# A change to a kernel

A Trainium2 kernel in raw Bass. Each change is traced through the code before it is run; then its result is given, and at the end why.

## The inputs

From the reference program:

~~~python
D_MODEL = 1024
BATCH = 1
SEQ = 256
DEPTH = 2
N_MIXERS = 4
ALPHA = (2 * DEPTH) ** 0.25
BETA = (8 * DEPTH) ** -0.25
LN_EPS = 1e-5
ML_HEADS = 4
ML_DV = D_MODEL // ML_HEADS
ML_DK = ML_DV // 2
ML_CHUNK = 64
ML_IN = 2 * ML_HEADS * ML_DK + 2 * D_MODEL + 4 * ML_HEADS
GLA_HEADS = 4
GLA_DK = D_MODEL // 2 // GLA_HEADS
GLA_DV = D_MODEL // GLA_HEADS
GLA_RANK = 16
GLA_TAU = 16.0
GLA_CHUNK = 32
GLA_IN = 2 * GLA_HEADS * GLA_DK + 2 * D_MODEL + 2 * GLA_RANK
LRU_WIDTH = D_MODEL
LRU_BLOCKS = 4
LRU_BW = LRU_WIDTH // LRU_BLOCKS
CONV_WIDTH = 4
LRU_C = 8.0
LRU_IN = 2 * LRU_WIDTH
MLA_HEADS = 8
MLA_NOPE = 128
MLA_ROPE = 64
MLA_DV = 128
MLA_Q_RANK = 384
MLA_KV_RANK = 256
MLA_IN = MLA_Q_RANK + MLA_KV_RANK + MLA_ROPE
ROPE_THETA = 10000.0
Q_BLOCK = 128
N_EXPERTS = 16
EXPERT_FF = 1024
CAPACITY_FACTOR = 2
N_MLSTM = (DEPTH - 0 + N_MIXERS - 1) // N_MIXERS
N_GLA = (DEPTH - 1 + N_MIXERS - 1) // N_MIXERS
N_LRU = (DEPTH - 2 + N_MIXERS - 1) // N_MIXERS
DEPTH_2 = 1
def setup_inputs(seed=0):
    out = dict(first_inputs(seed))
    for name, value in second_inputs(seed + 1).items():
        if name != "x":
            out[name + "_2"] = value
    return out
def setup_inputs(seed=0):
    import zlib
    import numpy as np
    out = dict(_drawn_inputs(seed))
    spreads = {}
    factors = {'mlstm_norm_g': 8.0,
     'gla_gate_b': 5.401,
     'gla_norm_g': 8.0,
     'attn_norm_2': 7.44,
     'ffn_norm_2': 3.907,
     'conv_b_2': 3.917,
     'final_norm_2': 2.865}
    for name, (base, spread) in spreads.items():
        noise = np.random.default_rng([zlib.crc32(name.encode()), seed]).standard_normal(out[name].shape)
        drawn = base * np.exp(spread * noise) if base else spread * noise
        out[name] = __import__('jax').numpy.asarray(drawn.astype(out[name].dtype))
    for name, factor in factors.items():
        out[name] = (out[name] * factor).astype(out[name].dtype)
    return out
~~~

## The kernel

This version passes the check below. Parts that the changes do not touch are left out, as marked.

~~~python
import math
from contextlib import ExitStack
import numpy as np
import concourse.bass as bass
from concourse import mybir
ALU = mybir.AluOpType
ACT = mybir.ActivationFunctionType
AX = mybir.AxisListType
F32 = mybir.dt.float32
U8 = mybir.dt.uint8
P = 128
S = 256
TT = S // P
D = 1024
KC = D // P
DEPTH = 2
ALPHA = (2 * DEPTH) ** 0.25
LN_EPS = 1e-5
RMS_EPS = 1e-6
BIG = 1e30
H = 4
DK = 128
DV = 256
VW = DV + 1
GLA_TAU = 16.0
RANK = 16
E = 16
CAP = 2 * S // E
EG = P // CAP
NG = E // EG
AH = 16
AD = 64
BUCKETS = 32
MAXDIST = 128
FF = 2816
FB = FF // P
UPT = FF // S
SLOTS = 9
TILE = 4096
TPE = 6
T_MLSTM = 0
T_MOE = [8, 112]
T_GLA = 104
T_QKV = 208
T_WO = 214
T_UP = 216
T_DOWN = T_UP + UPT
N_DOWN = (FB + 3) // 4
LEVELS = [64, 32, 16, 8, 4, 2, 1]
WROW = 3 * P
ROOM = 9392
ROOM_SLOTS = 2
ROOM_FREE = [T_MLSTM + 5, T_GLA + 5]
T_ONCE = [base + SLOTS + ROOM_SLOTS for base in T_MOE]
ONCE = SLOTS + ROOM_SLOTS
def ring_plan():
    slots, before = [], []
    last = {s: None for s in range(SLOTS)}
    for n in range(T_DOWN + N_DOWN):
        layer = next((i for i, base in enumerate(T_MOE) if base <= n < base + E * TPE), None)
        def freed(s):
            if s < SLOTS:
                return -1 if last[s] is None else last[s]
            had = last.get((layer, s))
            return ROOM_FREE[layer] + 0.5 if had is None else had
# ... lines 66 to 73 left out
        last[key] = n
    return slots, before
SLOT_OF, TILE_BEFORE = ring_plan()
def constants():
# ... lines 78 to 80 left out
    after = np.where(i[:, None] > i[None, :], BIG, 0).astype(np.float32)
    before = np.where(i[:, None] < i[None, :], BIG, 0).astype(np.float32)
    slots = np.tile(np.arange(1, CAP + 1, dtype=np.float32), (P, 1))
# ... lines 84 to 90 left out
    half = BUCKETS // 2
# ... lines 92 to 97 left out
def build(nc, t, out):
    with ExitStack() as ctx:
        build_in(nc, t, out, ctx)
def build_in(nc, t, out, ctx):
    def sem(name):
        return ctx.enter_context(nc.semaphore(name))
    def sbuf(name, cols, dt=F32):
        return ctx.enter_context(nc.sbuf_tensor(name, [P, cols], dt))
# ... lines 106 to 129 left out
    def rooms(*sizes):
        at, got = 0, []
        for n in sizes:
            got.append(room[:, at:at + n])
            at += n
        assert at <= ROOM, at
        return got
# ... lines 137 to 170 left out
    A = gb_t[:, :].rearrange("p (s h t) -> p s h t", s=TT, h=H)
# ... lines 172 to 175 left out
    ROUNDS, FIRST_ROUND = (4, 6), 8
# ... lines 177 to 211 left out
    CONV_ORDER = [0] + [i + 1 - j for i in range(1, UPT, 2) for j in range(2)]
    conv = conv_t.rearrange("p (b n s) -> p b n s", b=2, s=S)
    conv_cols = convw_t.rearrange("p (j n) -> p j n", j=4)
# ... lines 215 to 217 left out
    PAIRS = FB // 2
    spare = ring[:, SLOT_OF[T_UP + UPT - 1] * TILE:(SLOT_OF[T_UP + UPT - 1] + 1) * TILE]
    assert SLOT_OF[T_UP + UPT - 1] not in SLOT_OF[T_DOWN:]
    left_sums = {1: xT_t[:, 0:PAIRS * P], 2: spare[:, 0:PAIRS * P], 3: conv_t[:, 0:PAIRS * P],
                 4: spare[:, PAIRS * P:2 * PAIRS * P]}
    def left_block(tt, odd):
        return ffh[:, odd::2, tt * P:(tt + 1) * P]
    def left_sum(x):
        return left_sums[x].rearrange("p (n s) -> p n s", s=P)
    def right_block(i, odd, half):
        rows = min(4, FB - 4 * i)
        w = ring[:, SLOT_OF[T_DOWN + i] * TILE:SLOT_OF[T_DOWN + i] * TILE + rows * D]
        return w.rearrange("p (k n) -> p k n", k=rows)[:, odd::2, 512 * half:512 * (half + 1)]
    STEPS = (1, 2, 3, 6, 5, 7, 4)
    V_MLSTM, O_MLSTM, V_GLA, QK_GLA, O_GLA, V_ATT, Q_ATT, K_ATT, O_ATT = range(9)
    UPS = range(9, 9 + UPT // 2)
    T_BLOCK = (T_MLSTM + 2, T_MLSTM + 6, T_GLA, T_GLA + 2, T_GLA + 6, T_QKV, T_QKV + 2, T_QKV + 4, T_WO,
               *range(T_UP + 1, T_DOWN, 2))
    OUTPUTS, TURNED = (O_MLSTM, O_GLA, O_ATT), (QK_GLA, Q_ATT, K_ATT, *UPS)
    HALF = KC // 2
    BLOCK_BANKS = [{1: a, 2: b, 3: c, 6: a, 5: d, 7: a, 4: b} for a, b, c, d in (
        (0, 1, 2, 3), (4, 5, 6, 7), (0, 1, 2, 3), (2, 3, 0, 1), (4, 5, 6, 7), (4, 5, 6, 7), (0, 1, 2, 3), (4, 5, 6, 7),
        (4, 5, 6, 7), *(((0, 1, 2, 3) if u % 2 == 0 else (4, 5, 6, 7)) for u in UPS))]
    SUMS_OF = (0, 1, 2, 2, 3, 4, 4, 4, 5, *(6 for _ in UPS))
    sums_room = {2: gb_t[:, :], 4: room[:, 6144:6144 + 2048]}
    def tokens_block(tt, second):
        return xT[:, HALF * second:HALF * (second + 1), tt * P:(tt + 1) * P]
    def tokens_sum(u, x):
        r = sums_room.get(SUMS_OF[u], acc_t[:, :])
        return r[:, 512 * (x - 1):512 * x].rearrange("p (k s) -> p k s", s=P)
    def weight_block(u, second, columns):
        w = slot(T_BLOCK[u] + (1 - columns if u in OUTPUTS else columns)).rearrange("p (k n) -> p k n", k=KC)
        return w[:, HALF * second:HALF * (second + 1)]
    def product_done(eng, u, x, k=HALF - 1):
        if x == 4 or (x == 5 and u in OUTPUTS):
            eng.wait_ge(tile_used, T_BLOCK[u] + (1 if x == 5 else 2))
        else:
            counts = {1: 1, 2: 2, 3: 3 + k, 6: 7, 5: 8, 7: 8 if u in OUTPUTS else 9}
            eng.wait_ge(out_done, sum(8 if v in OUTPUTS else 9 for v in range(u)) + counts[x])
    PS = [ctx.enter_context(nc.psum_tensor(f"bank{i}", [P, 512], F32)) for i in range(8)]
    bias_dram = nc.dram_tensor("bias_rows_dram", (AH, WROW), F32, kind="Internal")
# ... lines 259 to 337 left out
    taps_done, conv_done, ff_silu, ff_ready = sem("taps_done"), sem("conv_done"), sem("ff_silu"), sem("ff_ready")
# ... lines 339 to 341 left out
    left_ready, down_step, sums_taken = sem("left_ready"), sem("down_step"), sem("sums_taken")
# ... lines 343 to 345 left out
    def slot(n):
        s = SLOT_OF[n]
        if s < SLOTS:
            return ring[:, s * TILE:(s + 1) * TILE]
        at = ROOM - (SLOTS + ROOM_SLOTS - s) * TILE
        return room[:, at:at + TILE]
    def tile_rows(n):
        if n in T_ONCE:
            return once_rows
        return [slot(n)[:, k * D:(k + 1) * D] for k in range(4)]
    def landings(n):
        twice = range(T_UP, T_DOWN)
        return 16 * sum(2 if m in twice else 1 for m in range(n + 1) if SLOT_OF[m] == SLOT_OF[n])
    def arrived(pe, n):
        pe.wait_ge(landed[SLOT_OF[n]], landings(n))
    class Chain:
        def __init__(self, eng, s):
            self.eng, self.s, self.n = eng, s, 0
        def link(self, ins):
            self.n += 1
            ins.then_inc(self.s, 1)
            self.eng.wait_ge(self.s, self.n)
    N_LEVELS = len(LEVELS) + 1
    def moved(ap, offset, *dims):
        return bass.AP(ap.tensor, ap.offset + offset, [ap.ap[0], *dims])
    def reversed_tiles(ap, n):
        return moved(ap, P - 1, [P, n], [-1, P])
    U_X0, U_Y0, U_M0, U_X1, U_Y1, U_M1, U_ATT, U_FFN, U_OUT = range(9)
    def tokens_count(use, tt):
        if use == U_ATT:
            return TT * (use - 1) + 2 * (tt + 1)
        return TT * (use - 1 + (use >= U_ATT)) + tt + 1
    def pieces_before(layer):
        return 4 * layer
    HEAD_NORMS, LAYER_NORMS, RMS_NORMS = (0, 3), (1, 2, 4, 5), (6, 7, 8)
    def root_count(n, tt):
        if n in (LAYER_NORMS[3], RMS_NORMS[0]):
            return TT * LAYER_NORMS[3] + 2 * tt + (1 if n == LAYER_NORMS[3] else 2)
        return TT * n + tt + 1
    def var_count(n, tt):
        return TT * n + tt + 1
    block = ctx.enter_context(nc.Block())
    @block.sync
    def _(sp):
        def free(n):
            if TILE_BEFORE[n] is not None:
                sp.wait_ge(tile_used, TILE_BEFORE[n] + 1)
                if TILE_BEFORE[n] in [T_BLOCK[u] for u in OUTPUTS]:
                    sp.wait_ge(weights_summed[4], HALF * (T_BLOCK.index(TILE_BEFORE[n]) + 1))
            elif SLOT_OF[n] >= SLOTS:
                sp.wait_ge(tokens_ready, tokens_count(U_Y0 if n < T_GLA else U_Y1, TT - 1))
        def load(n, src, dst=None):
            free(n)
            sp.dma_start(slot(n) if dst is None else dst, src).then_inc(landed[SLOT_OF[n]], 16)
        def columns(n, w, first, count):
            v = w.rearrange("(k p) n -> p k n", p=P)
            for j in range(count):
                load(n + j, v[:, :, first + 512 * j:first + 512 * (j + 1)],
                     slot(n + j).rearrange("p (k n) -> p k n", k=KC))
        def out_columns(n, w):
            v = w.rearrange("(k p) n -> p k n", p=P)
            for j in (1, 0):
                load(n + 1 - j, v[:, :, 512 * j:512 * (j + 1)], slot(n + 1 - j).rearrange("p (k n) -> p k n", k=KC))
        def experts(layer):
            ws = [t[w][layer].rearrange("e (p r k) n -> e r p (k n)", p=P, k=4)
                  for w in ("moe_w_gate", "moe_w_up", "moe_w_down")]
            for i in range(E * TPE):
                e, c = divmod(i, TPE)
                n, src = T_MOE[layer] + i, ws[c // 2][e, c % 2]
                if n in T_ONCE:
                    sp.wait_ge(logits_part, layer + 1)
                    sp.dma_start(gb_t[:, :], src[:, 0:2 * D]).then_inc(once_landed, 16)
                    for k in (2, 3):
                        sp.dma_start(once_rows[k], src[:, k * D:(k + 1) * D]).then_inc(once_landed, 16)
                elif i < E * TPE - 1:
                    load(n, src)
                else:
                    dst, src = (x.rearrange("p (k n) -> p k n", k=4) for x in (slot(n), src))
                    free(n)
                    sp.dma_start(dst[:, :, 0:512], src[:, :, 0:512]).then_inc(last_columns_landed, 16)
                    sp.dma_start(dst[:, :, 512:D], src[:, :, 512:D]).then_inc(landed[SLOT_OF[n]], 16)
        for tt in range(TT):
            sp.dma_start(x_tok[:, tt], t["x"][0, tt * P:(tt + 1) * P]).then_inc(x_landed[tt], 16)
# ... lines 429 to 477 left out
    def _(pool):
        def row(dst, src, s):
            pool.dma_start(dst, src.partition_broadcast(P)).then_inc(s, 16)
        def norm_rows(g, b):
            row(gain_row, g, rows_landed)
            row(bias_row, b, rows_landed)
# ... lines 484 to 499 left out
        def output_gate(layer, part):
            pool.wait_ge(piece_out, pieces_before(layer) + 2 + part)
            pool.wait_ge(gain_landed, 16 * (layer + 1))
            c = slice(512 * min(part, 1), 512 * min(part, 1) + 512)
            for i in (range(TT) if part == 0 else (part - 1,)):
                last = nc.gpsimd.tensor_tensor(gate[:, i, c], gate[:, i, c], ng_t[:, c], ALU.mult)
            last.then_inc(gate_ready, 1)
        def first_weight_sums(u):
            for j in range(2):
                arrived(pool, T_BLOCK[u] + j)
            for k in range(HALF):
                a, b = weight_block(u, 0, 1)[:, k], weight_block(u, 0, 0)[:, k]
                nc.gpsimd.tensor_tensor(a, a, b, ALU.subtract).then_inc(weights_summed[1], 1)
        def last_weight_sums(u):
            for x, second in ((3, 0), (4, 1)):
                for k in range(HALF):
                    product_done(pool, u, x - 2)
                    pool.wait_ge(weights_summed[2], HALF * u + k + 1)
                    a, b = weight_block(u, 1, 1)[:, k], weight_block(u, second, 0)[:, k]
                    nc.gpsimd.tensor_tensor(b, a, b, ALU.subtract).then_inc(weights_summed[x], 1)
        def moe_small(layer, u_moe):
            for tt in range(TT):
                pool.wait_ge(tokens_ready, tokens_count(u_moe, tt))
                nc.gpsimd.tensor_copy(x_perm[:, tt], x_tok[:, tt].rearrange("p (n k) -> p k n", k=KC)
                                      ).then_inc(perm_ready, 1)
            rows = [t["ln_g"][layer, 1], t["ln_b"][layer, 1], t["attn_norm_2"][0]]
            for i in range(ROUNDS[layer] // 2):
                pool.dma_start(norm_blocks[8 * i:8 * i + 8], rows[i].rearrange("(n p) -> n p", p=P)
                               ).then_inc(blocks_landed, 16)
# ... lines 529 to 554 left out
        HS = H * S
# ... lines 556 to 592 left out
        def bias_of(g):
            if g >= 2:
                pool.wait_ge(max_done, 4 * (g - 1))
            src = bass.AP(bias_dram, 4 * g * WROW, [[1, P], [WROW, 4], [1, S]])
            pool.dma_start(bias_flip[:, g % 2], src).then_inc(bias_landed[g % 2], 16)
        for g in range(2):
            bias_of(g)
# ... lines 600 to 612 left out
    def _(pe):
        mm = nc.tensor.matmul
        turn = nc.tensor.transpose
        def keep_busy(n, bank, left=consts[:, 0:P], right=consts[:, 0:S]):
            for _ in range(n):
                mm(bank[:, 0:right.shape[-1]], left, right, start=True, stop=True, skip_group_check=True)
        def turn_only(src, use, i):
            if use == U_X0:
                pe.wait_ge(x_landed[i], 16)
                pe.wait_ge(ident_landed, 16)
            else:
                pe.wait_ge(tokens_ready, tokens_count(use, i))
            for k in range(KC):
                if k == 4 and use in (U_Y0, U_Y1):
                    pe.wait_ge(heads_act, TT * (use == U_Y1) + i + 1)
                last = turn(PS[2 * i + k // 4][:, (k % 4) * P:(k % 4 + 1) * P], src[:, i, k * P:(k + 1) * P], ident)
                if k % 4 == 3:
                    last.then_inc(tr_done, 1)
        def turned_bank(use, b):
            if b < 3:
                pe.wait_ge(tr_act, 3 * use + b + 1)
            else:
                pe.wait_ge(tr_dve, use + 1)
        def turned_tile(use, i):
            pe.wait_ge(tr_act, 3 * use + 2 + i)
            if i == 1:
                pe.wait_ge(tr_dve, use + 1)
        def transposes(src, use, between=0):
            for i in range(TT):
                turn_only(src, use, i)
                if i == 0:
                    keep_busy(between, PS[3])
        def projected(i):
            pe.wait_ge(proj_act, i + 1)
            pe.wait_ge(proj_dve, i + 1)
        def piece(layer, n, p, bank, chunks=range(KC)):
            if p % 2 == 0 and chunks[0] == 0:
                arrived(pe, n)
# ... lines 651 to 661 left out
        def block_product(u, x):
            left, second, columns = {
                1: (tokens_block(0, 0), 0, 0), 2: (tokens_block(0, 1), 1, 0), 3: (tokens_sum(u, 4), 1, 1),
                6: (tokens_sum(u, 2), 1, 1), 5: (tokens_sum(u, 1), 0, 1), 7: (tokens_sum(u, 3), 0, 0),
                4: (tokens_block(1, 1), 1, 0)}[x]
            made = {4: 4, 5: 1, 6: 2, 7: 3}
            w = weight_block(u, second, columns)
            if x in (1, 2, 3):
                arrived(pe, T_BLOCK[u] + (1 - columns if u in OUTPUTS else columns))
            if x == 3:
                pe.wait_ge(blocks_summed, 4 * SUMS_OF[u] + 3)
            elif x == 6:
                pe.wait_ge(out_taken, 9 * u + 1)
            elif x == 7:
                pe.wait_ge(blocks_summed, 4 * SUMS_OF[u] + 4)
                pe.wait_ge(out_taken, 9 * u + 4)
            for k in range(HALF):
                if x in made:
                    pe.wait_ge(weights_summed[made[x]], HALF * u + k + 1)
                bank, first = PS[BLOCK_BANKS[u][x]], x not in (6, 7) and k == 0
                if u in TURNED:
                    for c in range(4):
                        last = mm(bank[:, c * P:(c + 1) * P], w[:, k, c * P:(c + 1) * P], left[:, k],
                                  start=(first and c == 0), stop=(k == HALF - 1), skip_group_check=True)
                else:
                    last = mm(bank[:, :], left[:, k], w[:, k], start=first, stop=(k == HALF - 1),
                              skip_group_check=True)
                if x == 3 or k == HALF - 1:
                    if x == 4:
                        last.then_inc(tile_used, 1 if u in OUTPUTS else 2)
                    else:
                        last.then_inc(tile_used if x == 5 and u in OUTPUTS else out_done, 1)
        def block_project(u, use=None, src=acc):
            if use is not None:
                turn_only(src, use, 0)
# ... lines 697 to 707 left out
        def mlstm():
# ... lines 709 to 722 left out
            pe.wait_ge(small_landed[1], 32)
            mm(PS[7][0:AH, 0:S], rel_T, dist_hot, start=True, stop=True).then_inc(relb_done, 1)
            pe.wait_ge(small_landed[0], 32)
            pe.wait_ge(gates_zero, 1)
# ... lines 727 to 776 left out
            def head_sums(h):
# ... lines 778 to 790 left out
                last.then_inc(num_done, 1)
            def gate_piece(p, first, last):
                if p >= 2 and first == 0:
                    pe.wait_ge(piece_out, p - 1)
                piece(0, T_MLSTM + 4 + p // 2, p, PS[5 + 2 * (p % 2)], range(first, last))
# ... lines 796 to 810 left out
        def gla():
# ... lines 812 to 840 left out
            for x in (3, 6, 5, 7, 4):
                block_product(QK_GLA, x)
            def fill(first, last):
                while first < last:
                    n, k = first // KC, first % KC
                    stop = min(KC, k + last - first)
                    if k == 0 and n >= 2:
                        pe.wait_ge(piece_out, pieces_before(1) + n - 1)
                    piece(1, T_GLA + 4 + n // 2, n, PS[n % 2], range(k, stop))
                    first += stop - k
# ... lines 851 to 886 left out
        def moe(layer, use):
# ... lines 888 to 917 left out
            def gather(g, quarter):
                for k in (2 * quarter, 2 * quarter + 1):
                    at = (2 * (quarter // 2) + k % 2) * P
                    for tt in range(TT):
                        last = mm(PS[quarter % 2][:, at:at + P], x_perm[:, tt, k, :],
                                  sels[g][:, tt], start=(tt == 0), stop=(tt == TT - 1))
                last.then_inc(xin_done, 1)
            for e in range(E):
                g, j = divmod(e, EG)
                n, m = n0 + e, m0 + g
                def tile(c):
                    if base + TPE * e + c in T_ONCE:
                        pe.wait_ge(once_landed, 48 * (layer + 1))
                    else:
                        arrived(pe, base + TPE * e + c)
                    return tile_rows(base + TPE * e + c)
                def up_products(c, r, bank):
                    if e == E - 1 and c == 2:
                        keep_busy(4, PS[0])
# ... lines 937 to 1009 left out
        def attention():
# ... lines 1011 to 1028 left out
            def turn_probs(h):
                pe.wait_ge(p_first, h + 1)
                if h >= 2:
                    pe.wait_ge(pt_copied[h % 2], h // 2)
                b, pr = PS[6 + h % 2], probs[:, h % 6]
                for c in range(3):
                    if c == 1:
                        pe.wait_ge(p_second, h + 1)
                    last = turn(b[:, c * P:(c + 1) * P], pr[:, c * P:(c + 1) * P], ident)
                last.then_inc(pt_done, 1)
            def values(pair):
# ... lines 1040 to 1043 left out
                for tt in range(TT):
                    for h in (2 * pair, 2 * pair + 1):
                        r = slice(AD * (h % 2), AD * (h % 2 + 1))
                        b, pT = PS[pair % 2], probsT[:, h % 2]
                        last = mm(b[r, tt * P:S], av[:, tt, h * AD:(h + 1) * AD],
                                  pT[:, 0:S] if tt == 0 else pT[:, S:S + P], start=(tt == 0), stop=(tt == 1),
                                  skip_group_check=True)
                        if tt == 1:
                            last.then_inc(o_done, 1)
# ... lines 1053 to 1059 left out
                turn_probs(2 * pair)
                turn_probs(2 * pair + 1)
            values(AH // 2 - 1)
            pe.wait_ge(o_copied, AH // 2)
            block_project(O_ATT)
        def ffn():
            turn_only(acc, U_FFN, 0)
            arrived(pe, T_UP)
            w = slot(T_UP).rearrange("p (k n) -> p k n", k=KC)
            for tt in range(TT):
                for c in range(4):
                    at = (c % 2) * S + tt * P
                    if (tt, c) == (0, 3):
                        turn_only(acc, U_FFN, 1)
                    for k in range(KC):
                        if c == 0 and k % 4 == 0:
                            turned_bank(U_FFN, 2 * tt + k // 4)
                        last = mm(PS[c // 2][:, at:at + P], w[:, k, c * P:(c + 1) * P], xT[:, k, tt * P:(tt + 1) * P],
                                  start=(k == 0), stop=(k == KC - 1), skip_group_check=True)
            last.then_inc(tile_used, 1)
            pe.wait_ge(small_landed[4], 64)
            for j in range(4):
                last = turn(PS[6][:, j * 2 * FB:(j + 1) * 2 * FB], conv_rows[:, j, :], ident[0:2 * FB, 0:2 * FB])
            last.then_inc(convT_done, 1)
            for u in UPS:
                for x in (1, 2, 3, 6, 5, 7, 4):
                    if (u, x) == (UPS[0], 3):
                        pe.wait_ge(convT_copied, 1)
                    elif (u, x) == (UPS[1], 1):
                        pe.wait_ge(conv_done, 1)
                    block_product(u, x)
            def product(x, left, odd, half, bank, first=True):
                made = {3: 4, 4: 2, 5: 1, 6: 2, 7: 3}
                for i in range(N_DOWN):
                    if x == 1:
                        pe.wait_ge(ff_ready, min(2 * i + 3, UPT))
                        arrived(pe, T_DOWN + i)
                    elif x == 4:
                        pe.wait_ge(right_ready[4], i + 1)
                    elif x in (5, 6, 7):
                        pe.wait_ge(right_ready[made[x]], i + 1)
                    w = right_block(i, odd, half)
                    for r in range(w.shape[1]):
                        p = 2 * i + r
                        last = mm(PS[bank][:, :], left[:, p], w[:, r], start=(first and p == 0), stop=(p == PAIRS - 1),
                                  skip_group_check=True)
                    last.then_inc(down_step, 1)
            pe.wait_ge(out_taken, 9 * UPS[-1] + 6)
            product(1, left_block(0, 0), 0, 0, 6)
            product(2, left_block(0, 1), 1, 0, 7)
            pe.wait_ge(left_ready, 3)
            pe.wait_ge(out_taken, 9 * (UPS[-1] + 1))
            product(3, left_sum(4), 1, 1, 4)
            pe.wait_ge(sums_taken, 1)
            product(6, left_sum(2), 1, 1, 6, first=False)
            product(5, left_sum(1), 0, 1, 5)
            pe.wait_ge(left_ready, 4)
            pe.wait_ge(sums_taken, 4)
            product(7, left_sum(3), 0, 0, 6, first=False)
            product(4, left_block(1, 1), 1, 0, 7)
        pe.sem_inc(turned, 1)
        pe.sem_inc(comb_done, 1)
        mlstm()
        moe(0, U_M0)
        gla()
        moe(1, U_M1)
        attention()
        ffn()
    @block.scalar
    def _(act):
        f = nc.scalar.activation
        chain = Chain(act, act_seq)
        link = chain.link
        def copy_turned(use, tt):
            for b in ((0, 1), (2,))[tt]:
                act.wait_ge(tr_done, 4 * use + b + 1)
                half = 4 * (b % 2)
                f(xT[:, half:half + 4, tt * P:(tt + 1) * P], PS[b][:, :].rearrange("p (k n) -> p k n", k=4), ACT.Copy
                  ).then_inc(tr_act, 1)
        def copy_transposes(use):
            for tt in range(TT):
                copy_turned(use, tt)
        def take_gate(first, n, bank, fn):
            act.wait_ge(piece_done, first + n + 1)
            c = slice((n // 2) * 512, (n // 2 + 1) * 512)
            if n == 0:
                f(gate[:, 0, c], bank[:, :], ACT.Copy).then_inc(piece_out, 1)
            elif n >= 2:
                f(gate[:, n % 2, c], bank[:, :], fn).then_inc(piece_out, 1)
            else:
                act.wait_ge(piece_out, first + n)
                f(gate[:, 0, c], gate[:, 0, c], fn)
                f(gate[:, 1, c], bank[:, :], fn).then_inc(piece_out, 1)
        def root(norm, tt, heads=1):
            c = slice(tt * heads, (tt + 1) * heads)
            act.wait_ge(var_ready, var_count(norm, tt))
            f(deviation[:, c], meanvar[:, c, 1], ACT.Sqrt, bias=ln_eps).then_inc(root_done, 1)
        def scale_heads(layer, tt):
            m = TT * layer + tt
            act.wait_ge(heads_gated, m + 1)
            act.wait_ge(heads_inv, m + 1)
            for h in range(H // 2, H):
                last = f(acc[:, tt, h * DV:(h + 1) * DV], PS[5 + 2 * tt][:, (h % 2) * DV:(h % 2 + 1) * DV], ACT.Identity,
                         scale=inv_spread[:, tt * H + h:tt * H + h + 1])
            last.then_inc(heads_act, 1)
        def exp_ahead():
            f(small[:, 250:251], ones[:, 0:1], ACT.Exp)
        def roots(norm, heads=1):
            for tt in range(TT):
                root(norm, tt, heads)
        def mlstm():
# ... lines 1171 to 1177 left out
            act.wait_ge(gates_done, 1)
            f(gates_all, PS[4][:, 0:S], ACT.Identity, bias=gate_bias).then_inc(gates_biased, 1)
            act.wait_ge(gates_split, 1)
            link(f(row_soft, PS[6][0:H, :], ACT.Abs))
            link(f(row_soft, row_soft, ACT.Exp, scale=-1.0))
            f(row_soft, row_soft, ACT.Ln, bias=1.0).then_inc(gate_soft, 1)
            act.wait_ge(tile_used, T_MLSTM + 2)
            f(kT[:, 0:512], PS[2][:, :], ACT.Copy).then_inc(proj_act, 1)
# ... lines 1186 to 1216 left out
        def gla():
# ... lines 1218 to 1224 left out
            link(f(acc_t[:, :], acc_t[:, :], ACT.Exp, scale=-1.0))
            f(acc_t[:, :], acc_t[:, :], ACT.Ln, bias=1.0).then_inc(z_soft, 1)
            for i in range(4 * N_LEVELS):
                x, key = (i // 2) % 2, i % 2
# ... lines 1229 to 1246 left out
        def moe(layer, use):
# ... lines 1248 to 1261 left out
            for e in range(E):
                g, j = divmod(e, EG)
                n, m = n0 + e, m0 + g
                if j == 0:
                    for half in range(2):
                        act.wait_ge(xin_done, 4 * m + 2 * half + 1)
                        f(xin_t[:, 512 * half:512 * half + S], PS[0][:, S * half:S * (half + 1)], ACT.Copy
                          ).then_inc(xin_act, 1)
                act.wait_ge(tile_used, base + TPE * e + 2)
                act.wait_ge(hid_done, n + 1)
                f(silu_g, PS[2][:, 0:S], ACT.Silu).then_inc(silu_done, 1)
                act.wait_ge(turned, n + 2)
                act.wait_ge(comb_done, 2 * n + 1)
# ... lines 1275 to 1287 left out
        def rms_root(u, tt):
            c, r = slice(tt, tt + 1), slice(2 + tt, 3 + tt)
            act.wait_ge(x_sum, TT * u + tt + 1)
            link(f(acc[:, tt], x_tok[:, tt], ACT.Square, accum_out=square_sum[:, c]))
            f(deviation[:, r], square_sum[:, c], ACT.Sqrt, scale=1.0 / D, bias=rms_eps).then_inc(root_done, 1)
        def attention():
            rms_root(0, 1)
            copy_turned(U_ATT, 1)
            def exps(h):
                act.wait_ge(max_done, h + 1)
                c, pr = 2 * (h % 6), probs[:, h % 6]
                f(pr[:, 0:P], pr[:, 0:P], ACT.Exp, bias=neg_max[:, c:c + 1], scale=-1.0,
                  accum_out=prob_sum[:, c:c + 1])
                f(pr[:, P:P + S], pr[:, P:P + S], ACT.Exp, bias=neg_max[:, c + 1:c + 2], scale=-1.0,
                  accum_out=prob_sum[:, c + 1:c + 2]).then_inc(probs_exp, 1)
            def copy_heads(pair):
                act.wait_ge(o_done, 2 * pair + 2)
                f(xT[:, pair, :], PS[pair % 2][:, 0:S], ACT.Copy).then_inc(o_copied, 1)
            exps(0)
            exps(1)
            for h in range(0, AH, 2):
                if h + 2 < AH:
                    exps(h + 2)
                if h >= 2:
                    copy_heads(h // 2 - 1)
                if h + 2 < AH:
                    exps(h + 3)
                act.wait_ge(pt_done, h + 1)
                if h >= 2:
                    act.wait_ge(o_done, h - 1)
                f(reversed_tiles(probsT[:, 0], 3), PS[6][:, 0:3 * P].rearrange("p (c n) -> p c n", n=P), ACT.Copy
                  ).then_inc(pt_copied[0], 1)
            copy_heads(AH // 2 - 1)
        def ffn():
            for tt in range(TT):
                rms_root(1, tt)
                copy_turned(U_FFN, tt)
            act.wait_ge(convT_done, 1)
            f(convw_t, PS[6][:, 0:8 * FB], ACT.Copy).then_inc(convT_copied, 1)
            act.wait_ge(convT_copied, 1)
            for s, i in enumerate(CONV_ORDER):
                if s == 0:
                    act.wait_ge(tile_used, T_UP + 1)
                else:
                    act.wait_ge(out_taken, 9 * UPS[(s - 1) // 2] + (7 if s % 2 else 9))
                if s >= 2:
                    act.wait_ge(ff_ready, s - 1)
                for c in range(4):
                    n = 2 * i + c % 2 + FB * (c // 2)
                    src = PS[c // 2][:, (c % 2) * S:(c % 2 + 1) * S] if s == 0 else pre[s % 2][:, c]
                    last = f(conv[:, s % 2, c], src, ACT.Identity, scale=conv_cols[:, 2, n:n + 1],
                             bias=conv_cols[:, 3, n:n + 1])
                last.then_inc(taps_done, 1)
                act.wait_ge(conv_done, s + 1)
                f(conv[:, s % 2, 0:2], conv[:, s % 2, 0:2], ACT.Silu).then_inc(ff_silu, 1)
            f(small[:, 250:251], ones[:, 0:1], ACT.Sqrt, bias=rms_eps)
            for i, (tt, j) in enumerate(((0, 0), (0, 1), (1, 1), (1, 0))):
                c = slice(512 * j, 512 * (j + 1))
                act.wait_ge(final_sum, i + 1)
                f(acc[:, tt, c], x_tok[:, tt, c], ACT.Square, accum_out=half_squares[:, 2 * tt + j:2 * tt + j + 1]
                  ).then_inc(final_square, 1)
                if i == 1:
                    final_deviation(0)
            final_deviation(1)
        def final_deviation(tt):
            act.wait_ge(final_total, tt + 1)
            f(deviation[:, 2 + tt:3 + tt], square_sum[:, tt:tt + 1], ACT.Sqrt, scale=1.0 / D, bias=rms_eps
              ).then_inc(final_root, 1)
        act.sem_inc(silu_done, 1)
        mlstm()
        moe(0, U_M0)
        gla()
        moe(1, U_M1)
        attention()
        ffn()
    @block.vector
    def _(dve):
        v = nc.vector
        chain = Chain(dve, dve_seq)
        link = chain.link
        def copy_transposes(use):
            dve.wait_ge(tr_done, 4 * use + 4)
            v.tensor_copy(xT[:, 4:8, P:S], PS[3][:, :].rearrange("p (k n) -> p k n", k=4)).then_inc(tr_dve, 1)
        def head_norm(layer, tt, src):
            n0, m = tt * H, TT * layer + tt
            dve.wait_ge(gate_ready, 3 * layer + 2 + tt)
            for h in range(H):
                last = v.scalar_tensor_tensor(PS[4 + 2 * tt + h // 2][:, (h % 2) * DV:(h % 2 + 1) * DV], src(h),
                                              meanvar[:, n0 + h, 0:1], gate[:, tt, h * DV:(h + 1) * DV],
                                              ALU.subtract, ALU.mult)
# ... lines 1378 to 1408 left out
        def left_and_right_sums(u):
            v.tensor_tensor(tokens_sum(u, 1), tokens_block(1, 0), tokens_block(1, 1), ALU.add).then_inc(blocks_summed, 1)
            dve.wait_ge(blocks_summed, 4 * SUMS_OF[u] + 1)
            v.tensor_tensor(tokens_sum(u, 2), tokens_sum(u, 1), tokens_block(0, 0), ALU.subtract).then_inc(blocks_summed, 1)
            dve.wait_ge(blocks_summed, 4 * SUMS_OF[u] + 2)
            v.tensor_tensor(tokens_sum(u, 4), tokens_block(0, 1), tokens_sum(u, 2), ALU.subtract).then_inc(blocks_summed, 1)
            v.tensor_tensor(tokens_sum(u, 3), tokens_block(0, 0), tokens_block(1, 0), ALU.subtract
                            ).then_inc(blocks_summed, 1)
        def second_weight_sums(u):
            for k in range(HALF):
                dve.wait_ge(weights_summed[1], HALF * u + k + 1)
                product_done(dve, u, 3, k)
                a, b = weight_block(u, 1, 1)[:, k], weight_block(u, 0, 1)[:, k]
                v.tensor_tensor(a, a, b, ALU.subtract).then_inc(weights_summed[2], 1)
        def stream(tt, j):
            return x_tok[:, tt, j * 512:(j + 1) * 512]
        def add_product(u, number, x, tt, j, scale=None, op=ALU.add):
            product_done(dve, u, x)
            if number > 1:
                dve.wait_ge(out_taken, 9 * u + number - 1)
            bank = PS[BLOCK_BANKS[u][x]]
            if scale is None:
                last = v.tensor_tensor(stream(tt, j), stream(tt, j), bank[:, :], op)
            else:
                last = v.scalar_tensor_tensor(stream(tt, j), stream(tt, j), scale, bank[:, :], ALU.mult, op)
            last.then_inc(out_taken, 1)
        def take_value(u, number, x, tt, j, op=ALU.add):
            product_done(dve, u, x)
            if number > 1:
                dve.wait_ge(out_taken, 9 * u + number - 1)
            bank, tokens, scale = PS[BLOCK_BANKS[u][x]][:, :], slice(tt * P, (tt + 1) * P), None
            if u == V_ATT:
                to = av[:, tt, 512 * j:512 * (j + 1)]
            elif u in TURNED:
                bank = bank.rearrange("p (c n) -> p c n", n=P)
                if u == QK_GLA:
                    to = (kT if j else qT).rearrange("p (c n) -> p c n", n=S)[:, :, tokens]
                    scale = None if j else DK ** -0.5
                elif u == Q_ATT:
                    to, scale = aqk[:, 4 * j:4 * (j + 1), tokens][:, :, ::-1], -AD ** -0.5
                elif u == K_ATT:
                    to = aqk[:, 8 + 4 * j:8 + 4 * (j + 1), tokens]
                else:
                    to = pre[j][:, :, tokens]
            else:
                to, bank = v_aug[:, tt, 2 * j:2 * (j + 1), 0:DV], bank.rearrange("p (h w) -> p h w", w=DV)
            if op is None:
                last = v.tensor_copy(to, bank) if scale is None else v.tensor_scalar(to, bank, scale, None, ALU.mult)
            elif scale is None:
                last = v.tensor_tensor(to, to, bank, op)
            else:
                last = v.scalar_tensor_tensor(to, bank, scale if op == ALU.add else -scale, to, ALU.mult, ALU.add)
            last.then_inc(out_taken, 1)
        def first_values(u):
            take_value(u, 1, 1, 0, 0, None)
            take_value(u, 2, 2, 0, 0)
            second_weight_sums(u)
            take_value(u, 3, 3, 0, 1, None)
        def middle_values(u):
            take_value(u, 4, 6, 0, 1)
            take_value(u, 5, 5, 0, 1)
            take_value(u, 6, 5, 1, 1, None)
            take_value(u, 7, 7, 1, 1)
            take_value(u, 8, 7, 1, 0, None)
        def last_values(u):
            take_value(u, 9, 4, 1, 0, ALU.subtract)
        def residual_norm(use, u):
# ... lines 1476 to 1508 left out
            def along(ap, d):
                r = ap[:, d * S:(d + 1) * S]
                return r if d == 0 else r[:, ::-1]
# ... lines 1512 to 1541 left out
            def weigh(h):
                dve.wait_ge(decay_done, h + 1)
                dve.wait_ge(scores_done, h + 1)
                w, sc = decay[:, h % 2], PS[6]
                for d, c, n, q in ((0, 0, 256, 0), (0, 256, 128, 384), (1, 0, 128, 0), (1, 128, 256, 256)):
                    last = v.tensor_tensor(w[:, d, c:c + n], w[:, d, c:c + n], sc[:, q:q + n], ALU.mult)
                last.then_inc(weights_done, 1)
# ... lines 1549 to 1617 left out
            def scale(m):
                x = m % 2
                if m >= 2:
                    dve.wait_ge(prod_done, m - 1)
                for w in range(2):
                    dve.wait_ge(decays_exp, 2 * m + w + 1)
                    c = w * H * S + 512 * x
                    v.tensor_tensor(qk_dec[:, w, 512 * x:512 * (x + 1)], qkT_t[:, c:c + 512],
                                    PS[4 + 2 * x + w][:, :], ALU.mult).then_inc(scaled_done, 1)
# ... lines 1627 to 1653 left out
                def out_of(h):
                    return PS[4 + 2 * tt + h // 2][:, (h % 2) * DV:(h % 2 + 1) * DV]
# ... lines 1656 to 1667 left out
        def rms(u, tt, gain):
            n = 2 + tt
            dve.wait_ge(root_done, root_count(RMS_NORMS[u], tt))
            link(v.reciprocal(inv_spread[:, n:n + 1], deviation[:, n:n + 1]))
            if tt == 0:
                dve.wait_ge(*((rows_written, sum(ROUNDS)), (rows_landed, 32 * 2 + 16), (gain_landed, 48))[u])
            v.scalar_tensor_tensor(acc[:, tt], x_tok[:, tt], inv_spread[:, n:n + 1], gain,
                                   ALU.mult, ALU.mult).then_inc(tokens_ready, 1)
        def moe(layer, use):
            copy_transposes(use)
            dve.wait_ge(logits_done, layer + 1)
            v.tensor_reduce(row_max_r, PS[1][:, 0:TT * E].rearrange("p (t e) -> p t e", t=TT), AX.X, ALU.max,
                            negate=True).then_inc(router_max, 1)
            dve.wait_ge(aff_exp, layer + 1)
            link(v.reciprocal(inv_sum_r, row_sum_r))
# ... lines 1683 to 1695 left out
            def select(g, of):
                for tt in range(TT):
                    last = v.tensor_tensor(
                        sels[g][:, tt].rearrange("p (e c) -> p e c", c=CAP),
                        slot_ids.unsqueeze(1).to_broadcast([P, EG, CAP]),
                        of[:, tt * E + g * EG:tt * E + (g + 1) * EG].unsqueeze(2).to_broadcast([P, EG, CAP]),
                        ALU.is_equal)
                return last
# ... lines 1704 to 1707 left out
            for e in range(E):
                g, j = divmod(e, EG)
                n, m = n0 + e, m0 + g
                if j == 0:
                    for half in range(2):
                        dve.wait_ge(xin_done, 4 * m + 2 * half + 2)
                        v.tensor_copy(xin_t[:, 512 * half + S:512 * half + 2 * S], PS[1][:, S * half:S * (half + 1)]
                                      ).then_inc(xin_dve, 1)
# ... lines 1716 to 1766 left out
        def attention():
# ... lines 1768 to 1771 left out
            for u in (V_ATT, Q_ATT, K_ATT):
                first_values(u)
                middle_values(u)
                last_values(u)
            def maxima(h):
                dve.wait_ge(s_done, h + 1)
                dve.wait_ge(bias_landed[(h // 4) % 2], 16 * (h // 8 + 1))
                if h >= 6:
                    dve.wait_ge(pt_done, h - 5)
                b, c, pr = PS[2 + h % 4], 2 * (h % 6), probs[:, h % 6]
                for at, n, j in ((0, P, c), (P, S, c + 1)):
                    last = v.tensor_tensor_reduce(pr[:, at:at + n], b[:, at:at + n],
                                                  bias_flip[:, (h // 4) % 2, h % 4, S - n:S], 1.0, 3e38,
                                                  ALU.add, ALU.min, neg_max[:, j:j + 1])
                last.then_inc(max_done, 1)
            def scale(h):
                dve.wait_ge(probs_exp, h + 1)
                c, pr = 2 * (h % 6), probs[:, h % 6]
                v.reciprocal(inv_prob[:, c:c + 2], prob_sum[:, c:c + 2]).then_inc(inv_ready, 1)
                dve.wait_ge(inv_ready, h + 1)
                v.tensor_scalar(pr[:, 0:P], pr[:, 0:P], inv_prob[:, c:c + 1], None, ALU.mult).then_inc(p_first, 1)
            for h in range(4):
                maxima(h)
            scale(0)
            scale(1)
            for pair in range(AH // 2):
                h = 2 * pair
                if pair + 2 < AH // 2:
                    maxima(h + 4)
                    maxima(h + 5)
                if pair + 1 < AH // 2:
                    scale(h + 2)
                dve.wait_ge(pt_done, h + 2)
                if pair >= 1:
                    dve.wait_ge(o_done, h)
                v.tensor_copy(reversed_tiles(probsT[:, 1], 3), PS[7][:, 0:3 * P].rearrange("p (c n) -> p c n", n=P)
                              ).then_inc(pt_copied[1], 1)
                if pair + 1 < AH // 2:
                    scale(h + 3)
            dve.wait_ge(o_copied, AH // 2)
            add_to_stream(1, bias_row)
        def ffn():
            copy_transposes(U_FFN)
            dve.wait_ge(convT_copied, 1)
            def convolve(s):
                i = CONV_ORDER[s]
                dve.wait_ge(taps_done, s + 1)
                for back in (1, 2):
                    for c in range(4):
                        n = 2 * i + c % 2 + FB * (c // 2)
                        u = PS[c // 2][:, (c % 2) * S:(c % 2 + 1) * S - back] if s == 0 else pre[s % 2][:, c, 0:S - back]
                        dst = conv[:, s % 2, c, back:S]
                        last = v.scalar_tensor_tensor(dst, u, conv_cols[:, 2 - back, n:n + 1], dst, ALU.mult, ALU.add)
                    if back == 1:
                        link(last)
                last.then_inc(conv_done, 1)
            def gated(s):
                i = CONV_ORDER[s]
                dve.wait_ge(ff_silu, s + 1)
                dve.wait_ge(conv_done, s + 1)
                v.tensor_tensor(ffh[:, 2 * i:2 * i + 2, :], conv[:, s % 2, 0:2], conv[:, s % 2, 2:4], ALU.mult
                                ).then_inc(ff_ready, 1)
            dve.wait_ge(tr_act, 3 * U_FFN + 3)
            dve.wait_ge(tr_dve, U_FFN + 1)
            left_and_right_sums(UPS[0])
            convolve(0)
            for g, u in enumerate(UPS):
                dve.wait_ge(conv_done, 2 * g + 1)
                take_value(u, 1, 1, 0, 0, None)
                gated(2 * g)
                take_value(u, 2, 2, 0, 0)
                second_weight_sums(u)
                take_value(u, 3, 3, 0, 1, None)
                middle_values(u)
                convolve(2 * g + 1)
                last_values(u)
                gated(2 * g + 1)
                convolve(2 * g + 2)
            gated(UPT - 1)
            dve.wait_ge(ff_ready, UPT)
            dve.wait_ge(tile_used, T_UP + UPT)
            v.tensor_tensor(left_sum(1), left_block(1, 0), left_block(1, 1), ALU.add).then_inc(left_ready, 1)
            dve.wait_ge(left_ready, 1)
            v.tensor_tensor(left_sum(2), left_sum(1), left_block(0, 0), ALU.subtract).then_inc(left_ready, 1)
            dve.wait_ge(left_ready, 2)
            v.tensor_tensor(left_sum(4), left_block(0, 1), left_sum(2), ALU.subtract).then_inc(left_ready, 1)
            v.tensor_tensor(left_sum(3), left_block(0, 0), left_block(1, 0), ALU.subtract).then_inc(left_ready, 1)
            for i in range(N_DOWN):
                arrived(dve, T_DOWN + i)
                v.tensor_tensor(right_block(i, 0, 1), right_block(i, 0, 1), right_block(i, 0, 0), ALU.subtract
                                ).then_inc(right_ready[1], 1)
            final_norm()
        def final_norm():
            def step(x, i=N_DOWN - 1):
                dve.wait_ge(down_step, N_DOWN * STEPS.index(x) + i + 1)
            taken = 0
            def add(tt, j, bank, op=ALU.add):
                nonlocal taken
                c = slice(512 * j, 512 * (j + 1))
                if taken:
                    dve.wait_ge(sums_taken, taken)
                taken += 1
                v.tensor_tensor(x_tok[:, tt, c], x_tok[:, tt, c], PS[bank][:, :], op).then_inc(sums_taken, 1)
            def added():
                dve.wait_ge(sums_taken, taken)
                dve.sem_inc(final_sum, 1)
            def total(tt):
                dve.wait_ge(final_square, 2 * tt + 2)
                v.tensor_tensor(square_sum[:, tt:tt + 1], half_squares[:, 2 * tt:2 * tt + 1],
                                half_squares[:, 2 * tt + 1:2 * tt + 2], ALU.add).then_inc(final_total, 1)
            def scale(tt, j):
                c = slice(512 * j, 512 * (j + 1))
                v.scalar_tensor_tensor(acc[:, tt, c], x_tok[:, tt, c], inv_spread[:, 2 + tt:3 + tt], ng_t[:, c],
                                       ALU.mult, ALU.mult).then_inc(final_rows, 1)
# ... lines 1886 to 1889 left out
            added()
            for i in range(N_DOWN):
                step(3, i)
                dve.wait_ge(right_ready[1], i + 1)
                v.tensor_tensor(right_block(i, 1, 1), right_block(i, 1, 1), right_block(i, 0, 1), ALU.subtract
                                ).then_inc(right_ready[2], 1)
            step(3)
            add(0, 1, 4)
            for i in range(N_DOWN):
                dve.wait_ge(right_ready[2], i + 1)
                v.tensor_tensor(right_block(i, 0, 0), right_block(i, 1, 1), right_block(i, 0, 0), ALU.subtract
# ... lines 1901 to 1935 left out
_INS = ["x", "mlstm_w_in", "mlstm_gate_b", "mlstm_norm_g", "mlstm_w_out", "gla_w_in", "gla_gate_w",
# ... lines 1937 to 1939 left out
def kernel(**inputs):
# ... lines 1941 to 1946 left out
    tensors = {name: nc.dram_tensor(f"in_{name}", a.shape, mybir.dt.from_np(a.dtype), kind="ExternalInput").ap()
               for name, a in arrays.items()}
    out = nc.dram_tensor("out_x", (1, S, D), F32, kind="ExternalOutput").ap()
# ... lines 1950 to 1953 left out
~~~

## The check

Each version is built for the chip and then run in the instruction-level simulator with its race detector on. The run must end, and the outputs must be finite and agree with the reference within bounds. A version can fail by a data race, a semaphore race, a deadlock, NaN or inf, wrong values, a read of memory that it has not written, or a refusal by the build. The simulator fills memory that was never written with NaN and refuses most reads of bytes that still belong to an earlier tile.

## Change 1, to the kernel above

~~~diff
--- before.py
+++ after.py
@@ -1090,20 +1090,22 @@
                     block_product(u, x)
             def product(x, left, odd, half, bank, first=True):
                 made = {3: 4, 4: 2, 5: 1, 6: 2, 7: 3}
-                for i in range(N_DOWN):
+                blocks = [(i, r) for i in range(N_DOWN) for r in range(right_block(i, odd, half).shape[1])]
+                if x == 1:
+                    blocks.append(blocks.pop(UPT - 2))
+                for i, r in blocks:
+                    p, w = 2 * i + r, right_block(i, odd, half)
                     if x == 1:
-                        pe.wait_ge(ff_ready, min(2 * i + 3, UPT))
+                        pe.wait_ge(ff_ready, CONV_ORDER.index(p) + 1)
                         arrived(pe, T_DOWN + i)
-                    elif x == 4:
+                    elif x == 4 and r == 0:
                         pe.wait_ge(right_ready[4], i + 1)
-                    elif x in (5, 6, 7):
+                    elif x in (5, 6, 7) and r == 0:
                         pe.wait_ge(right_ready[made[x]], i + 1)
-                    w = right_block(i, odd, half)
-                    for r in range(w.shape[1]):
-                        p = 2 * i + r
-                        last = mm(PS[bank][:, :], left[:, p], w[:, r], start=(first and p == 0), stop=(p == PAIRS - 1),
-                                  skip_group_check=True)
-                    last.then_inc(down_step, 1)
+                    last = mm(PS[bank][:, :], left[:, p], w[:, r], start=(first and (i, r) == blocks[0]),
+                              stop=((i, r) == blocks[-1]), skip_group_check=True)
+                    if r == w.shape[1] - 1:
+                        last.then_inc(down_step, 1)
             pe.wait_ge(out_taken, 9 * UPS[-1] + 6)
             product(1, left_block(0, 0), 0, 0, 6)
             product(2, left_block(0, 1), 1, 0, 7)
@@ -1335,11 +1337,12 @@
                 for c in range(4):
                     n = 2 * i + c % 2 + FB * (c // 2)
                     src = PS[c // 2][:, (c % 2) * S:(c % 2 + 1) * S] if s == 0 else pre[s % 2][:, c]
-                    last = f(conv[:, s % 2, c], src, ACT.Identity, scale=conv_cols[:, 2, n:n + 1],
-                             bias=conv_cols[:, 3, n:n + 1])
-                last.then_inc(taps_done, 1)
-                act.wait_ge(conv_done, s + 1)
-                f(conv[:, s % 2, 0:2], conv[:, s % 2, 0:2], ACT.Silu).then_inc(ff_silu, 1)
+                    f(conv[:, s % 2, c], src, ACT.Identity, scale=conv_cols[:, 2, n:n + 1],
+                      bias=conv_cols[:, 3, n:n + 1]).then_inc(taps_done, 1)
+                if s % 2 == 0:
+                    for done in range(max(s - 1, 0), s + 1):
+                        act.wait_ge(conv_done, done + 1)
+                        f(conv[:, done % 2, 0:2], conv[:, done % 2, 0:2], ACT.Silu).then_inc(ff_silu, 1)
             f(small[:, 250:251], ones[:, 0:1], ACT.Sqrt, bias=rms_eps)
             for i, (tt, j) in enumerate(((0, 0), (0, 1), (1, 1), (1, 0))):
                 c = slice(512 * j, 512 * (j + 1))
@@ -1813,17 +1816,19 @@
         def ffn():
             copy_transposes(U_FFN)
             dve.wait_ge(convT_copied, 1)
-            def convolve(s):
+            def convolve(s, between=None):
                 i = CONV_ORDER[s]
-                dve.wait_ge(taps_done, s + 1)
                 for back in (1, 2):
                     for c in range(4):
+                        dve.wait_ge(taps_done, 4 * s + c + 1)
                         n = 2 * i + c % 2 + FB * (c // 2)
                         u = PS[c // 2][:, (c % 2) * S:(c % 2 + 1) * S - back] if s == 0 else pre[s % 2][:, c, 0:S - back]
                         dst = conv[:, s % 2, c, back:S]
                         last = v.scalar_tensor_tensor(dst, u, conv_cols[:, 2 - back, n:n + 1], dst, ALU.mult, ALU.add)
                     if back == 1:
                         link(last)
+                        if between is not None:
+                            last_values(between)
                 last.then_inc(conv_done, 1)
             def gated(s):
                 i = CONV_ORDER[s]
@@ -1838,16 +1843,16 @@
             for g, u in enumerate(UPS):
                 dve.wait_ge(conv_done, 2 * g + 1)
                 take_value(u, 1, 1, 0, 0, None)
-                gated(2 * g)
+                second_weight_sums(u)
                 take_value(u, 2, 2, 0, 0)
-                second_weight_sums(u)
+                for s in range(max(2 * g - 1, 0), 2 * g + 1):
+                    gated(s)
                 take_value(u, 3, 3, 0, 1, None)
                 middle_values(u)
-                convolve(2 * g + 1)
-                last_values(u)
-                gated(2 * g + 1)
+                convolve(2 * g + 1, between=u)
                 convolve(2 * g + 2)
-            gated(UPT - 1)
+            for s in (UPT - 2, UPT - 1):
+                gated(s)
             dve.wait_ge(ff_ready, UPT)
             dve.wait_ge(tile_used, T_UP + UPT)
             v.tensor_tensor(left_sum(1), left_block(1, 0), left_block(1, 1), ALU.add).then_inc(left_ready, 1)
~~~

### Trace

1. The diff in order.
 - PE `product`: one list `blocks` of (i, r); for x == 1 entry `UPT - 2` goes last. Touches the `ff_ready`, `landed`, `right_ready` and `down_step` waits and counts, the start/stop flags, and banks 4 to 7.
 - ACT `ffn`: `taps_done` is raised per c (4 per s); the Silus move to even s, two at a time. Touches `conv`, `conv_done`, `ff_silu`.
 - DVE `convolve`: waits `4 * s + c + 1`; `last_values(between)` sits between the two backs.
 - DVE loop: `second_weight_sums` goes before value 2, gates lag by up to two, and two gates follow the loop.

2. Constants: FB = 22, UPT = 11, PAIRS = 11, N_DOWN = 6, UPS = 9..13. `CONV_ORDER` = [0, 2, 1, 4, 3, 6, 5, 8, 7, 10, 9].

3. `product`, the list. `right_block` has 2 rows for i = 0..4 and 1 for i = 5, so `blocks` has 11 entries with p = 2i + r. For x == 1, pop(9) removes (4, 1), so the order is p = 0..8, 10, 9. The waits `CONV_ORDER.index(p) + 1` are 1, 3, 2, 5, 4, 7, 6, 9, 8, 10, 11. `gated(s)` writes `ffh[:, 2 * i:2 * i + 2]` with i = CONV_ORDER[s], and `left_block(0, 0)[:, p]` reads ffh row 2p. If gates run in s order, each wait covers exactly the rows read. Product 2 has no such wait, but follows the wait for 11 on the same queue.

4. Flags and counts. Start is on (0, 0), as before. Stop is on (4, 1) for x = 1 and (5, 0) otherwise. Products 6 and 7 keep first=False and accumulate on bank 6; TensorE adds where the bits are set, so the order of the terms inside a product does not matter. `down_step` rises at r == 1 for i = 0..4 and at r == 0 for i = 5: six per product. In product 1 the fifth rise now belongs to i = 5 and the sixth to i = 4. Could a partial `step(1, i)` be misled? The printed partial wait is `step(3, i)`, whose product keeps natural order. Lines 1886 to 1889 and 1901 to 1935 are left out. The printed write to `right_block(i, 0, 0)`, which product 1 reads, comes after `step(3)`, that is after count 18, so product 1 is long finished.

5. The r == 0 waits. For x = 4, 5, 6, 7 the wait is taken on r = 0, and r = 1 of the same i follows on the same queue. For i = 5 only r = 0 exists. Covered.

6. DVE gate order. g = 0: range(0, 1) gives 0. g = 1: 1, 2. g = 2: 3, 4. g = 4: 7, 8. After the loop: 9, 10. All eleven run in s order, so step 3's premise holds.

7. ACT order and deadlock. s = 0: taps, `conv_done` 1, Silu 0. s = 1: `out_taken` 9·9 + 7, taps. s = 2: `out_taken` 9·9 + 9 and `ff_ready` 1, taps, then `conv_done` 2, Silu 1, `conv_done` 3, Silu 2.
 On DVE, g = 0: value 1, second sums, value 2, gated(0) (ff_silu 1), values 3 to 8, convolve(1) back 1, value 9, back 2 (conv_done 2), convolve(2). ACT's s = 1 needs value 7, already given; its s = 2 needs value 9 and gated(0), both given before convolve(2) waits for taps 9 to 12. g = 1: gated(1), gated(2) need ff_silu 2 and 3, which need only conv_done 2 and 3. ACT s = 3 needs ff_ready 2, supplied there. Last trip: ACT s = 10 needs value 9 of u = 13 and ff_ready 9, and gated(8) is done in g = 4; it then does Silus 9 and 10, feeding the two final gates. No cycle.

8. Does moving `second_weight_sums` ahead of value 2 starve PE? It needs `weights_summed[1]` from Pool and `product_done(dve, u, 3, k)`. Product 3 waits on `blocks_summed` and arrival, and no `out_taken` of this u. Product 6 waits for `out_taken` 9u + 1, already given by value 1. Product 4, reusing product 2's bank, comes after product 7's wait for 9u + 4. Closed for both deadlock and bank reuse.

9. `conv` reuse. Taps for s overwrite `conv[:, s % 2]` used by s - 2; `ff_ready >= s - 1` means gated(s - 2) finished, which itself waited for the Silu of s - 2. With Silu delayed, s = 3 writes half 1 only after gated(1). Ordered.

10. `pre` reuse with value 9 inside `convolve(2g + 1)`. Values 8 and 9 write pre[0] at tokens 128..255; `convolve(2g + 1)` reads pre[1]. ACT's even taps, which read pre[0], wait for value 9. The next trip's value 1 waits `conv_done` 2g + 1, after both readers of pre[0] for s = 2g. Values 3 to 7 of the next trip write pre[1] after that same `conv_done` wait, which also covers convolve(2g - 1), and after its taps. `link(last)` still separates back 1 from back 2, and `last` is rebound in the back 2 loop, so `conv_done` rides on back 2's fourth op.

11. Per-c waits, SBUF. DVE c reads and writes `conv[:, s % 2, c]` after tap c (`4 * s + c + 1`), while ACT writes c + 1 elsewhere. ACT and DVE both only read pre. `taps_done` rises from ACT alone and in order: one producer per wait value, hence no semaphore race in the printed code.

12. Per-c waits at s = 0, where `u = PS[c // 2]...`. After tap 0, DVE may read PS[0] columns 0..254 while ACT's tap 1 reads PS[0] columns 256..511. Formerly DVE waited for all four taps. The Trainium skill says of PSUM that two engines on one bank and quadrant at once collide, reads against reads included. Does a line separate them? No wait does. Both are reads, so bytes cannot race; the question is overlap in time. Both streams start from `convT_copied`. DVE first runs the four 512-element fp32 ops of `left_and_right_sums`, near 0.6 µs each by the VectorE cost row (58 + 512 cycles at 0.96 GHz), about 2.4 µs. ACT's four 256-element taps cost about 0.4 µs each by the PSUM row, about 1.5 µs, or somewhat over 2 µs with pointer operand costs. ACT's tap 1 should have left bank 0 well before DVE reaches it, and tap 3 bank 1 likewise. The hazard is real on paper, but the expected schedule leaves it unmet.

13. After the loop: `left_sum(3)` overwrites conv_t after `ff_ready` UPT, so every Silu and gate has finished; `left_sum(1)` still waits `tile_used`. PE's product 1 starts in bank 6 after value 6 of u = 13, whose banks 6 and 7 are drained by values 3 to 6. Nothing DVE does before the final gates depends on product 1.

14. Weighing: counts, gate order, buffer reuse and liveness all close. The riskiest new access is DVE's early read of PS[0] and PS[1] at s = 0 beside ACT's taps on the same banks. It is read against read, and held apart only by the four sums that precede `convolve(0)`. If bank use is judged by ordering alone, B follows; otherwise the run should finish with the right values. The forecast is a pass, with that doubt.

Verdict before the run: it passes the check (chance of passing: 67 in 100).

### Result

The version failed with a data race.

~~~text
PsumBankConflict: PSUM bank conflict (core 0): DVE READ(bank0) and the earlier Activation READ(bank0) both use PSUM bank 0, partitions 0-31, and nothing orders them: the earlier instruction is Activation instruction #310 and engine DVE is only synchronized with Activation instructions through #309.
Prior Instruction I-7757 : ACT Activation out=[dt.float32@phase_room_set+5888:[[9392, 128], [1, 256]]] in=[dt.float32@bank0_set+256:[[512, 128], [1, 256]], dt.float32@phase_room_set+7813:[[9392, 128], [1, 1]], dt.float32@phase_room_set+7769:[[9392, 128], [1, 1]], 0] func=ActivationFunctionType.Identity  update:S[taps_done]++1
Current Instruction I-9420 : DVE TensorScalarPtr wait:S[taps_done]>=1 out=[dt.float32@phase_room_set+5633:[[9392, 128], [1, 255]]] in=[dt.float32@bank0_set:[[512, 128], [1, 255]], dt.float32@phase_room_set+7724:[[9392, 128], [1, 1]], dt.float32@phase_room_set+5633:[[9392, 128], [1, 255]]] op0=AluOpType.mult reverse0=False op1=AluOpType.add reverse1=False apply_transpose=False is_tensor_scalar_addr=False is_scalar_tensor_tensor=True is_tensor_tensor_scan=False negate_second_output=False 
~~~

## Trying a fix

Step 12 found this: #310 is tap 1, reading `bank0_set+256`; I-9420 is DVE's c = 0 read after `taps_done` 1, which covers only #309. At s = 0 both taps of a bank must be counted: 2, 2, 4, 4. Later s read SBUF.

~~~diff
--- before.py
+++ after.py
@@ -1821,5 +1821,5 @@
                 for back in (1, 2):
                     for c in range(4):
-                        dve.wait_ge(taps_done, 4 * s + c + 1)
+                        dve.wait_ge(taps_done, 4 * s + (c | 1 if s == 0 else c) + 1)
                         n = 2 * i + c % 2 + FB * (c // 2)
                         u = PS[c // 2][:, (c % 2) * S:(c % 2 + 1) * S - back] if s == 0 else pre[s % 2][:, c, 0:S - back]
~~~

At s = 0 DVE reads PS[0] only after taps 0 and 1, and PS[1] only after taps 2 and 3; ACT on PS[1] beside DVE on PS[0] uses different banks. All four taps are raised without waiting for DVE's convolution, so no cycle arises, and no count changes. The remaining risk is a second fault hidden behind the first, perhaps in the moved value 9 or in omitted final-norm lines; the printed orderings close. Chance of passing: 89 in 100.

The patched version passed the check.

The race detector reports no race in this run and the outputs agree; the patched version was not run on a chip. The patch cures the fault: at s = 0 each DVE step waits for both taps of its own bank. It gives up only the one-tap lead of c = 0 and c = 2 there. DVE may still work on bank 0 while ACT reads bank 1, and every later s keeps its per-c wait.

## Why change 1 failed

The deciding rule is the message's, and the Trainium skill's page on PSUM gives it too: reads of one bank and quadrant by two engines collide when they overlap in time, even in disjoint columns, and the check asks that a wait order them. Before the change, `last.then_inc(taps_done, 1)` followed the fourth tap and DVE waited for `s + 1`.

On a chip, overlapping reads would raise `PSUM_COLLISION` and mostly return wrong data; whether these two overlap depends on timing, so harm is unclear.

The trace in hindsight. Step 12 reached the exact pair and quoted the rule, then let it go: "the expected schedule leaves it unmet". It let rough durations stand for order, whereas the check faults the two reads because "nothing orders them", whatever their timing. Its remark "Both are reads, so bytes cannot race" does not help either: the result counts this pair of reads as a data race. The Trainium skill's rule, too, is to guard PSUM by semaphore per bank and quadrant.

Having written that no wait separates the reads, the step had enough to forecast the failure. Step 14 kept the condition "If bank use is judged by ordering alone, B follows" but chose the other side without evidence. The bank 1 case, DVE c = 2 against tap 3, got only a timing remark and was never checked as wait 3 against a fourth increment. The patched version orders that pair as well. On recount, steps 3, 4, 6 and 7 hold.

To carry over. When a wait covering several instructions is split into finer counts, check PSUM operands by bank and 32-partition quadrant, not by column: accesses of two engines to the same one must be ordered, whichever comes first, and estimated durations do not replace a semaphore.
